# A change to a kernel

A Trainium2 kernel in raw Bass. Each change is traced through the code before it is run; then its result is given, and at the end why.

## The inputs

From the reference program:

~~~python
D_MODEL = 1024
BATCH = 1
SEQ = 256
DEPTH = 1
GRID_W = 64
CTX_LEN = 256
EPS = 1e-6
D_RNN = 1024
LRU_HEADS = 8
LRU_BW = D_RNN // LRU_HEADS
CONV_W = 4
CONV_PAD_L = 2
LRU_C = 8.0
HG_HEADS = 8
HG_DK = 128
HG_DV = 128
HG_WIDTH = HG_HEADS * HG_DK
HG_VW = HG_HEADS * HG_DV
CHUNK = 32
SPLITS = (D_RNN, 2 * D_RNN, 2 * D_RNN + HG_WIDTH, 2 * D_RNN + 2 * HG_WIDTH, 2 * D_RNN + 3 * HG_WIDTH,
          2 * D_RNN + 3 * HG_WIDTH + HG_VW, 2 * D_RNN + 3 * HG_WIDTH + 2 * HG_VW,
          2 * D_RNN + 3 * HG_WIDTH + 2 * HG_VW + D_MODEL)
IN_WIDTH = 2 * D_RNN + 3 * HG_WIDTH + 2 * HG_VW + 2 * D_MODEL
N_GROUPS = 4
EXP_PER_GROUP = 8
N_EXPERTS = N_GROUPS * EXP_PER_GROUP
TOP_K = 2
D_EXPERT = 512
kernel_name = "hybrid_rglru_hgrn2_hmoe_dit_block"
F32 = jnp.float32
~~~

The reference program's inputs, by name, type and shape:

~~~text
x: float32 [1, 256, 1024]
c: float32 [1, 1024]
ctx: float32 [1, 256, 1024]
c_ctx: float32 [1024]
w_mod: float32 [1, 1024, 6144]
b_mod: float32 [1, 6144]
norm1_g: float32 [1, 1024]
w_in: float32 [1, 1024, 9216]
conv_w: float32 [1, 4, 1024]
conv_b: float32 [1, 1024]
lru_wa: float32 [1, 2, 8, 128, 128]
lru_ba: float32 [1, 2, 1024]
lru_wx: float32 [1, 2, 8, 128, 128]
lru_bx: float32 [1, 2, 1024]
lru_lam: float32 [1, 2, 1024]
hg_lb: float32 [2, 1024]
hg_norm_g: float32 [1, 1024]
w_proj_a: float32 [1, 1024, 1024]
w_proj_b: float32 [1, 1024, 1024]
w_out: float32 [1, 1024, 1024]
norm2_g: float32 [1, 1024]
w_rg: float32 [1, 1024, 4]
b_rg: float32 [1, 4]
w_re: float32 [1, 1024, 32]
b_re: float32 [1, 32]
w1: float32 [1, 32, 1024, 512]
w3: float32 [1, 32, 1024, 512]
w2: float32 [1, 32, 512, 1024]
final_g: float32 [1024]
~~~

## The kernel

This version passes the check below. Parts that the changes do not touch are left out, as marked.

~~~python
import concourse.bass as bass
from concourse import mybir
from contextlib import ExitStack
D = 1024
P = 128
KT = D // P
T = 256
GW = 64
ROWS = T // GW
HEADS = 8
CH = 32
NCH = T // CH
MID = CH // 2
EPS = 1e-6
NE = 32
NG = 4
EPG = NE // NG
F = 512
SLOTS = 64
# ... lines 20 to 27 stand in the diff
BIG = 1e30
BLK = {"a": 0, "ay": 1, "q": 2, "ff": 3, "fb": 4, "v": 5, "og": 6, "ga": 7, "gb": 8}
ORDER = ["a", "q", "ay", "ff", "fb", "v", "og", "ga", "gb"]
SHARED = {"ay": "q", "ga": "og"}
V_CW, V_CB, V_BA, V_BX, V_LAM, V_LB, V_HG, V_N1, V_N2 = 0, 4, 5, 7, 9, 11, 13, 14, 15
# ... lines 33 to 39 stand in the diff
A_WMOD = A_WLRU + 512
A_PRO = 7680
A_R = A_WMOD + 4096
A_YA = 6 * SLOT
A_CS = A_YA - 256
A_YB = A_YA + 2048
A_GA = A_YB + 2048
A_GB = A_GA + 2048
A_HT = A_GB + 2048
EDGE = 6
TU = T + 2
# ... lines 51 to 56 stand in the diff
    f32 = mybir.dt.float32
    u32 = mybir.dt.uint32
# ... lines 59 to 61 left out
    AX = mybir.AxisListType
    with ExitStack() as es:
        arena = es.enter_context(nc.sbuf_tensor("arena", [P, ARENA], f32))
        def at(start, *shape):
            n = 1
            for s in shape:
                n *= s
            v = arena[:, start:start + n]
            if len(shape) == 2:
                v = v.rearrange("p (a b) -> p a b", a=shape[0])
            if len(shape) == 3:
                v = v.rearrange("p (a b c) -> p a b c", a=shape[0], b=shape[1])
            return v
        def sb(name, *shape, dt=f32):
            return es.enter_context(nc.sbuf_tensor(name, [P, *shape], dt))
        sems = {}
        def S(name):
            if name not in sems:
                sems[name] = es.enter_context(nc.semaphore(name))
            return sems[name]
        ident = sb("ident", P)
        mean_w = sb("mean_w", P)
        ones = sb("ones", T)
        resets = sb("resets", T)
        causal = [sb("causal_f", P), sb("causal_b", P)]
        before = sb("before", P)
        slot_no = sb("slot_no", SLOTS)
        prows = at(A_T + 5120, 2, P)
        par = sb("par", NV, HEADS)
        par2 = sb("par2", 64)
        quad = sb("quad", 2)
# ... lines 93 to 96 left out
        ssq = sb("ssq", 4)
        rstd = sb("rstd", 4)
        hp = sb("hp", NV)
        etot = sb("etot", 2, NCH)
        w_rt = sb("w_rt", KT, NG + NE)
        b_rt = sb("b_rt", NG + NE)
        spt = sb("spt", 5, 16)
# ... lines 104 to 109 stand in the diff
        bank = [es.enter_context(nc.psum_tensor(f"bank{i}", [P, 512], f32)) for i in range(8)]
        PJ = [bank[0], bank[1]]
        GT = [bank[2], bank[3]]
        TB, KB, AB, OB = bank[4:8]
# ... lines 114 to 116 left out
        wmod = at(A_WMOD, KT, 512)
        wpro = [at(A_PRO + 4096 * i, KT, 512) for i in range(4)]
        csil = at(A_CS, KT, 2, 16)
# ... lines 120 to 156 left out
        xr = at(A_HT, 2, D)
        x1 = at(A_HT + 2048, 2, D)
# ... lines 159 to 197 stand in the diff
        o += 4 * COLS
        cnt, key, pos, cap, over, start, end, lift = (at(o + NE * i, NE) for i in range(8))
        o += 8 * NE
        ids_f = at(o, COLS)
# ... lines 202 to 219 stand in the diff
        def arrived(u):
            return 16 * sum(UNITS[v][1] for v in range(u % 2, u + 1, 2))
        def per_expert(v, n):
            return v.rearrange("p t (e s) -> p t e s", e=n)
        ACC = [[bank[0], bank[1]], [bank[2], bank[3]]]
        UX, VY, CY, GX = bank[4:8]
# ... lines 226 to 231 stand in the diff
        wpa_v, wpb_v, wo_v = (w[0].rearrange("(k p) n -> p k n", p=P) for w in (w_proj_a, w_proj_b, w_out))
        w1_v, w3_v, w2_v = (w[0].rearrange("e (p k) n -> e p (k n)", p=P) for w in (w1, w3, w2))
        rows = [(conv_w[0], 4), (conv_b, 1), (lru_ba[0], 2), (lru_bx[0], 2), (lru_lam[0], 2), (hg_lb, 2),
                (hg_norm_g, 1), (norm1_g, 1), (norm2_g, 1)]
        def this(h, d=None):
            return h + 2 if d is None else 2 * h + d + 3
        def last(h, d=None):
            return h + 1 if d is None else 2 * h + d + 1
        def chunks(v):
# ... lines 241 to 247 stand in the diff
                     " ig_out tz_out ln_out aa_out exps_out ec_out e4_out e1_out kdT_out sqrt_out g_out lc_out w_out prod_k prod_q att_out fac_out lv_out q0_out scan_out iu_out b_out kdc_out qe3_out ra_mm ix_mm").split()
        MOE_SEMS = "m1 m3 mtc mtg hotc sh gm ctc gtc hw".split()
# ... lines 250 to 252 left out
        def _(sp):
# ... lines 254 to 257 left out
            for i in PRO_ORDER:
                sp.dma_start(wpro[i], wm_v[:, :, 512 * i:512 * i + 512]).then_inc(S(f"pro_in{i}"), 16)
            def head_loads(h, first):
                for n, used in zip(ORDER, ("a", "q", "q", "ff", "fb", "v", "og", "og", "gb")):
# ... lines 262 to 265 left out
                    sp.dma_start(wblk[n], wi_v[:, :, bass.ds(BLK[n] * D + h * P, P)]).then_inc(S("in_" + SHARED.get(n, n)), 16)
# ... lines 267 to 284 left out
            def proj_loads(m, b, first):
# ... lines 286 to 289 left out
                mm = m if isinstance(m, int) else 2 * m + b
# ... lines 291 to 304 left out
            sp.wait_ge(S("gb_mm"), this(HEADS - 1))
            for t in range(2):
                sp.dma_start(xr[:, t, :], x_cm[32 * t:32 * t + 32]).then_inc(S("xr_in"), 16)
            sp.dma_start(fin_g, final_g[None, :].to_broadcast([P, D])).then_inc(S("xr_in"), 16)
            src = {"w1": w1_v, "w3": w3_v, "w2": w2_v}
            def free(u, kind):
                if kind == "w2":
                    sp.wait_ge(S("my"), this(u, 1))
                else:
                    sp.wait_ge(S({"w1": "m1", "w3": "m3"}[kind]), this(u))
            def chosen(column):
                return sp.value_load(ids_i[0:1, column], min_val=0, max_val=NE - 1)
            for n, (at_u, k, b) in enumerate(LOADS):
                c0, wide = UNITS[at_u]
# ... lines 319 to 326 stand in the diff
                    experts = [c0 + i if c0 < FIXED else chosen(slice(c0 + i, c0 + i + 1)) for i in range(wide)]
                if n >= len(RING):
                    free(*LOADS[n - len(RING)][:2])
                sp.dma_start(wslot(k, b, at_u), src[k][experts[b]]).then_inc(S(f"in_{k}_{at_u % 2}"), 16)
            sp.wait_ge(S("items_ready"), 1)
# ... lines 332 to 345 stand in the diff
                i = pool.memset(const[:], 1.0)
            i.then_inc(S("consts"), 1)
# ... lines 348 to 351 left out
            keep(ident[:], 0, [[1, P]], -1, ALU.is_equal).then_inc(S("ident_set"), 1)
# ... lines 353 to 356 left out
            keep(causal[1][:], 0, [[-1, P]], 1).then_inc(S("consts"), 1)
# ... lines 358 to 406 left out
        def _(pe):
            mm = pe.matmul
# ... lines 409 to 416 left out
            pe.transpose(bank[7][:, P:P + 64], prows[0:64, 1, :], ident[0:64, 0:64]).then_inc(S("par_T"), 1)
# ... lines 418 to 426 left out
            def mod_rows(dst, w):
                for k in range(KT):
                    r = 32 * (k % 4)
# ... lines 430 to 438 stand in the diff
                pe.wait_ge(S(f"pro_in{i}"), 16)
                mod_rows(bank[2 + n], wpro[i]).then_inc(S("pro_rows"), 1)
# ... lines 441 to 447 stand in the diff
            pro_sums(0)
            pro_rows(1)
# ... lines 450 to 460 left out
            with pe.Fori(0, HEADS) as h:
# ... lines 462 to 465 left out
                def loaded(n, times=1):
                    pe.wait_ge(S("in_" + n), (h + 1) * (16 * times))
# ... lines 468 to 512 left out
                def outputs(d):
# ... lines 514 to 516 left out
                    for t in range(2):
                        s = slice(P * t, P * t + P)
                        mm(OB[:, s], vv[:, t, :], att[d][:, t, :], start=d == 0 and t == 0, stop=False,
                           skip_group_check=True)
# ... lines 521 to 523 left out
                    mm(OB[:, 0:T], far[d][:, 0, :], q0[d], start=False, stop=d == 1,
                       skip_group_check=True).then_inc(S("inter_mm"), 1)
                loaded("a")
                pe.wait_ge(S("ig_out"), last(h, 1))
                down_k(GT[1][:, 0:EDGE + T], W("a"), h_edge_x).then_inc(S("a_mm"), 1)
# ... lines 529 to 531 left out
                down_k(PJ[1][:, T:], W("ay"), h_x).then_inc(S("q_mm"), 1)
                loaded("ff")
                pe.wait_ge(S("gb_out"), last(h))
                down_k(PJ[0][:], W("ff"), h_all).then_inc(S("ff_mm"), 1)
                gate_products(0)
                loaded("fb")
                pe.wait_ge(S("ay_out"), this(h))
# ... lines 539 to 548 stand in the diff
                    i = down_k(PJ[0][:, P * t:P * t + P], lambda k: h_ct[:, k, EDGE + P * t:EDGE + P * t + P], W("v"))
                i.then_inc(S("v_mm"), 1)
                decayed_keys_T(0)
                loaded("og", 2)
                pe.wait_ge(S("fb_out"), this(h))
                down_k(PJ[1][:, 0:T], W("og"), h_x)
                decayed_keys_T(1)
                down_k(PJ[1][:, T:], W("ga"), h_x, end=KT - LATE)
# ... lines 557 to 563 stand in the diff
                down_k(PJ[0][:, 0:T], W("gb"), h_x, end=KT - LATE)
                outputs(1)
                down_k(PJ[0][:, 0:T], W("gb"), h_x, first=KT - LATE).then_inc(S("gb_mm"), 1)
                pe.wait_ge(S("osq_out"), this(h))
                pe.wait_ge(S("att_out"), this(h, 1))
                mm(AB[:, 0:T], mean_w[:], osq, start=True, stop=True).then_inc(S("rms_mm"), 1)
# ... lines 570 to 642 left out
            pe.wait_ge(S("sel_out"), 1)
# ... lines 644 to 646 left out
            mm(bank[0][:, NE:2 * NE], before[:], sel[:, 1, :], start=False, stop=True).then_inc(S("rank_mm"), 1)
            mm(bank[1][:, 0:NE], ones[:, 0:P], sel[:, 0, :], start=True, stop=False)
            mm(bank[1][:, 0:NE], ones[:, 0:P], sel[:, 1, :], start=False, stop=True).then_inc(S("rank_mm"), 1)
            def gather(half):
                for k in range(4):
                    kt = 4 * half + k
                    for t in range(2):
# ... lines 654 to 688 stand in the diff
                for t in range(2):
                    i = pe.transpose(CY[:, P * t:P * t + P], hotw[:, t, :], ident[:])
                i.then_inc(S("mtc"), 1)
                pe.wait_ge(S("gm"), this(q))
# ... lines 693 to 706 stand in the diff
                gather(half)
            for at_u, (_, n) in enumerate(UNITS):
                unit(at_u, at_u, n, (str(at_u % 2), arrived(at_u)))
# ... lines 710 to 717 stand in the diff
            r0 = 0
            for v, n in rows:
# ... lines 720 to 724 left out
            for t in range(4):
                act.wait_ge(S("x_in" if t < 2 else "ctx_in"), 32)
                A(junk[:, t, :], tok[:, t, :], ACT.Square, accum_out=ssq[:, t:t + 1]).then_inc(S("ssq_out"), 1)
            act.wait_ge(S("ms_out"), 1)
            A(rstd[:], rstd[:], ACT.Sqrt).then_inc(S("rms_out"), 1)
# ... lines 730 to 736 left out
            def rows_part(n):
                act.wait_ge(S("pro_rows"), n + 1 + n // 2)
                A(wpro[PRO_ORDER[n]][:, 0, :], bank[2 + n][:], ACT.Copy).then_inc(S("pro_part"), 1)
# ... lines 740 to 760 left out
            with act.Fori(0, HEADS) as h:
# ... lines 762 to 810 left out
                exps(0)
                forget(1, PJ[1], "fb_mm", "fb_out")
# ... lines 813 to 820 stand in the diff
                A(vv.rearrange("p a b -> p (a b)"), PJ[0][:], ACT.Copy).then_inc(S("v_out"), 1)
                def keys_out(d):
                    act.wait_ge(S("kdt_mm"), this(h, d))
                    act.wait_ge(S("att_mm"), last(h, d))
                    A(kdT[d].rearrange("p a b -> p (a b)"), (TB, KB)[d][:, 0:T], ACT.Copy).then_inc(S("kdT_out"), 1)
                keys_out(0)
                keys_out(1)
                act.wait_ge(S("og_mm"), this(h))
# ... lines 829 to 831 left out
                for d in range(2):
                    act.wait_ge(S("w_out"), this(h, d))
                    A(tz[d], tz[d], ACT.Sqrt, scale=2.0).then_inc(S("sqrt_out"), 1)
                act.wait_ge(S("inter_mm"), this(h, 1))
                act.wait_ge(S("rms_mm"), last(h))
                A(osq, OB[:, 0:T], ACT.Square).then_inc(S("osq_out"), 1)
                act.wait_ge(S("rms_mm"), this(h))
                act.wait_ge(S("on_out"), last(h))
                A(orr, AB[:, 0:T], ACT.Sqrt, bias=eps_t[:, 0:1]).then_inc(S("orms_out"), 1)
                act.wait_ge(S("gb_mm"), this(h))
                A(s_gb[:, h, :], PJ[0][:, 0:T], ACT.Sigmoid).then_inc(S("gb_out"), 1)
            def square(t, hf):
                act.wait_ge(S("x1_out"), 2 * t + hf + 1)
                s = slice(512 * hf, 512 * hf + 512)
                A(junk2[:, t, s], x1[:, t, s], ACT.Square, accum_out=ssq[:, 2 * hf + t:2 * hf + t + 1]).then_inc(S("ssq_out"), 1)
            def x1T_copy(t, hf):
                act.wait_ge(S("x1_T"), 2 * t + hf + 1)
                A(x1T[:, 4 * hf:4 * hf + 4, P * t:P * t + P],
                  bank[(6, 2)[t] + hf][:].rearrange("p (k n) -> p k n", k=4), ACT.Copy).then_inc(S("x1T_out"), 1)
# ... lines 851 to 853 left out
            x1T_copy(0, 1)
            square(1, 0)
# ... lines 856 to 862 stand in the diff
                A(xn[:, t, :].rearrange("q (k p) -> q p k", p=P), x1[:, t, :].rearrange("q (p k) -> q p k", p=P),
                  ACT.Identity, scale=rstd[:, t:t + 1]).then_inc(S("xn_out"), 1)
# ... lines 865 to 869 left out
            A(mod_pk.rearrange("p a b -> p (a b)"), bank[6][:, 0:2 * 8], ACT.Copy).then_inc(S("x1T_out"), 1)
            act.wait_ge(S("x1T_out"), 4)
            def xg_out(half, g):
                act.wait_ge(S("mx"), this(g, half))
                for k in range(4):
                    kt = 4 * half + k
                    i = A(xg[:, kt, :], (GX if half else UX)[:, P * k:P * k + P], ACT.Identity,
                          scale=mod_pk[:, 1, kt:kt + 1], bias=mod_pk[:, 0, kt:kt + 1])
# ... lines 878 to 884 stand in the diff
                act.wait_ge(S("mtc"), this(q))
                act.wait_ge(S("mc"), last(q, 1))
                A(ct.rearrange("p a b -> p (a b)"), CY[:, 0:2 * P], ACT.Copy).then_inc(S("ctc"), 1)
# ... lines 888 to 907 stand in the diff
            class Chain:
                def __init__(self, name, base=0, per=None):
                    self.sem, self.base, self.n, self.per = S(name), base, 0, per
                def __call__(self, ins):
                    self.n += 1
                    ins.then_inc(self.sem, 1)
                    dve.wait_ge(self.sem, self.base + self.n)
            serial = Chain("serial_step")
# ... lines 916 to 923 left out
            cp(par2[:], bank[7][:, P:P + 64]).then_inc(S("par_copy"), 1)
# ... lines 925 to 929 left out
            dve.wait_ge(S("ssq_out"), 4)
# ... lines 931 to 941 left out
            acc = spt[:, 0, :]
# ... lines 943 to 953 left out
            for step, k0 in ((1, 0), (2, 4)):
# ... lines 955 to 959 left out
                part = lambda v: v.rearrange("p (a m s) -> p a m s", a=2, s=2)[:, :, ks, :]
                b_part = par2[:, 0:16].rearrange("p (a m) -> p a m", a=2)[:, :, ks]
                flat = modA[:].rearrange("p m s -> p (m s)")
# ... lines 963 to 976 left out
            dve.wait_ge(S("h_ct_out"), 1)
            cp(h_ct[:, :, 0:3], h_ct[:, :, EDGE + T:EDGE + T + 3])
# ... lines 979 to 985 stand in the diff
                    return hp[:, v:v + 1]
                dve.wait_ge(S("aa_out"), last(h, 1))
                dve.wait_ge(S("yb_out"), last(h))
                cp(hp[:], par[:, :, h]).then_inc(S("hp_out"), 1)
                dve.wait_ge(S("hp_out"), this(h))
                dve.wait_ge(S("a_out"), this(h))
# ... lines 992 to 994 left out
                for n, k in enumerate((2, 0, 1, 3)):
                    for dst, window in parts:
                        if n == 0:
                            i = ts(dst, window(k), col(V_CW + k), col(V_CB), ALU.mult, ALU.add)
                        else:
                            i = stt(dst, window(k), col(V_CW + k), dst, ALU.mult, ALU.add)
# ... lines 1001 to 1011 stand in the diff
                    dve.wait_ge(S("kdc_out"), last(h, d))
                    link(ts(gg[d], gg[d], col(V_OML), col(V_LBV), ALU.mult, ALU.add))
                    ts(kk[d], gg[d], -1.0, 1.0, ALU.mult, ALU.add).then_inc(S("g_out"), 1)
                def logs(d):
# ... lines 1016 to 1030 left out
                    tt(d4[d].rearrange("p (c s) -> p c s", s=CH),
                       lc[:, :, tot:tot + 1].to_broadcast([P, NCH, CH]), lc, ALU.subtract).then_inc(S("lc_out"), 1)
# ... lines 1033 to 1159 left out
            dve.wait_ge(S("xr_in"), 48)
            for t in range(2):
                if t:
                    dve.wait_ge(S("gate_mm"), 3)
                    tt(b_rt[:], b_rt[:], bank[2][:, 0:NG + NE], ALU.add).then_inc(S("rt_prep"), 1)
                for hf in range(2):
                    dve.wait_ge(S("wo_mm"), 2 * t + hf + 1)
                    s = slice(512 * hf, 512 * hf + 512)
                    link(tt(x1[:, t, s], bank[(4, 0)[t] + hf][:], gate1[:, s], ALU.mult))
                    tt(x1[:, t, s], x1[:, t, s], xr[:, t, s], ALU.add).then_inc(S("x1_out"), 1)
            dve.wait_ge(S("x1_T"), 4)
            cp(x1T[:, 4:8, P:], bank[3][:].rearrange("p (k n) -> p k n", k=4)).then_inc(S("x1T_out2"), 1)
            dve.wait_ge(S("ssq_out"), 8)
# ... lines 1173 to 1179 stand in the diff
            for t in range(2):
                i = stt(lg[:, t, :], bank[5][:, 64 * t:64 * t + NG + NE], rstd[:, t:t + 1], b_rt[:], ALU.mult, ALU.add)
# ... lines 1182 to 1186 left out
            tt(rt_g[:, :, 1, :], lgg, bc(R(0), NG), ALU.subtract).then_inc(S("rt_sub"), 1)
# ... lines 1188 to 1205 left out
            link(dve.tensor_reduce(R(4), rt[:, 4], AX.X, ALU.max))
            link(tt(rt[:, 5], rt[:, 4], bc(R(4), NE), ALU.is_equal))
# ... lines 1208 to 1213 stand in the diff
            link(ts(R(7), R(6), 1.0, None, ALU.add))
            link(dve.reciprocal(R(7), R(7)))
            link(tt(R(8), R(7), R(2), ALU.mult))
# ... lines 1217 to 1263 stand in the diff
            cp(ck[:, :, 0:FIXED], cw[:, :, 0:FIXED])
            dve.wait_ge(S("rank_mm"), 2)
# ... lines 1266 to 1274 left out
            cp(ids_i[:, 0:NE], ids_f[:, 0:NE]).then_inc(S("ids_ready"), 1)
            weighted(0, 2, 0)
            dve.wait_ge(S("hw"), this(0))
# ... lines 1278 to 1284 left out
            dve.wait_ge(S("hw"), this(1))
            one_hots(FIXED, 4, 2)
            extra = slot_no[:, TOP:TOP + N_EXTRA]
# ... lines 1288 to 1291 left out
            for m in range(1, T // SLOTS):
                link(stt(over, key, float(SLOTS * m), over, ALU.is_gt, ALU.add))
            link(dve.tensor_tensor_scan(end, ones[:, 0:NE], over, float(TOP), ALU.mult, ALU.add))
            link(tt(start, end, over, ALU.subtract))
            link(stt(lift, start, float(SLOTS), cap, ALU.mult, ALU.subtract))
            tt(table[:, 0:N_EXTRA, :], along(start, N_EXTRA), down_(extra, NE), ALU.is_le)
            link(tt(picked, along(end, N_EXTRA), down_(extra, NE), ALU.is_gt))
            link(tt(picked, picked, table[:, 0:N_EXTRA, :], ALU.mult))
            gated(1)
            rows_y(1)
            weighted(FIXED, 4, 2)
            dve.wait_ge(S("hw"), this(2))
            one_hots(FIXED + 4, 4, 3)
# ... lines 1305 to 1314 left out
            cp(ids_i[:, NE:], ids_f[:, NE:]).then_inc(S("items_ready"), 1)
            gated(2)
            rows_y(2)
            for q in range(3, NU):
# ... lines 1319 to 1325 stand in the diff
            n_pairs = dve.value_load(n_i[0:1, 0:1], min_val=TOP // 2, max_val=(TOP + N_EXTRA) // 2)
            with dve.Fori(0, n_pairs) as p:
                q = p + NU
                weighted(p * 2 + C_ITEM, 2, q)
                dve.wait_ge(S("hw"), this(q))
# ... lines 1331 to 1352 stand in the diff
def kernel(**inputs):
    import numpy as np
# ... lines 1355 to 1366 left out
~~~

## The check

Each version is built for the chip and then run in the instruction-level simulator with its race detector on. The run must end, and the outputs must be finite and agree with the reference within bounds. A version can fail by a data race, a semaphore race, a deadlock, NaN or inf, wrong values, a read of memory that it has not written, or a refusal by the build. The simulator fills memory that was never written with NaN and refuses most reads of bytes that still belong to an earlier tile. The race detector takes semaphore waits and drains, with what follows from them, as order. Queue order serves between TensorE's matmuls and transposes, except in the row-tile case below; on another engine it does not order a compute instruction's write after an earlier compute instruction's read, whatever the distance. It also counts as data races, when nothing orders them, two engines on one PSUM bank and 32-partition quadrant, reads included; two matmuls from different row tiles of one tiling mode into one bank and quadrant; and two Pool instructions in which different Q7 cores both read or both write the same 16 partitions, the cores being counted from each operand's start partition. A wait on an engine's compute instruction covers its earlier compute instructions. Most reads of SBUF or PSUM bytes last written under another tensor's name are refused, padding included.

## Change 1, to the kernel above

~~~diff
--- before.py
+++ after.py
@@ -20,8 +20,9 @@
 NARROW = 32
 FIXED = 4
 TOP = 4
-UNITS = [(e, 2) for e in range(0, FIXED, 2)] + [(c0, 4) for c0 in range(FIXED, NE - TOP, 4)]
+UNITS = [(e, 2) for e in range(0, FIXED, 2)] + [(c0, 4) for c0 in range(FIXED, NE - TOP - 4, 4)]
 NU = len(UNITS)
+C_LAST = NE - TOP - 4
 C_ITEM = NE - TOP
 N_EXTRA = 16
 COLS = NE + N_EXTRA + 2
@@ -33,7 +34,6 @@
 V_NSP, V_PSP, V_LBV, V_OML = 16, 18, 20, 21
 NV = 22
 SLOT = 4096
-RING = (1, 2, 3, 4, 5, 6, 0, 7)
 PRO_ORDER = (0, 2, 1, 3)
 A_WBLK = 0
 A_WLRU = 9 * 1024
@@ -51,6 +51,7 @@
 A_MG = A_HT + KT * (EDGE + 2 * T)
 A_T = A_MG + 2048
 ARENA = A_T + 11784
+RING = tuple(SLOT * i for i in (1, 2, 3, 4, 5, 6, 0)) + (A_T, 7 * SLOT, A_HT)
 def build(nc, x, c, ctx_in, c_ctx, w_mod, b_mod, norm1_g, w_in, conv_w, conv_b, lru_wa, lru_ba, lru_wx, lru_bx,
           lru_lam, hg_lb, hg_norm_g, w_proj_a, w_proj_b, w_out, norm2_g, w_rg, b_rg, w_re, b_re,
           w1, w3, w2, final_g, out):
@@ -104,6 +105,7 @@
         ids_i = sb("ids_i", COLS, dt=i32)
         n_i = sb("n_i", 1, dt=i32)
         eps_t = sb("eps_t", 1)
+        sd = sb("sd", 2)
         zeros = sb("zeros", NCH)
         cw = sb("cw", 2, NE)
         octet = sb("octet", 8)
@@ -159,39 +161,36 @@
         gate1, gate2, fin_g = (at(A_T + 8192 + 1024 * j, D) for j in range(3))
         spread = at(A_T + 11264, 240)
         turned = at(A_T + 11504, KT, 2 * 8)
-        mod_pk = at(A_T + 11632, 2, KT)
         diag = at(A_HT + 3072, KT, P)
         w_sh = at(A_HT + 3072, KT, NG + NE)
         m1 = [at(A_HT + 2048 + 512 * b, T) for b in range(2)]
         m2 = [at(A_HT + 2048 + 512 * b + 256, T) for b in range(2)]
         junk2 = at(A_GB, 2, D)
-        res = at(A_T, D)
         xn = at(A_MG, 2, D)
         x1T = at(A_GA, KT, T)
-        xg = at(A_HT, KT, 2 * SLOTS)
-        o = A_T + 2048
+        o = A_T + SLOT
+        xg = at(o, KT, P)
+        o += 1024
         hot = at(o, 2, P)
         o += 256
         hotw = at(o, 2, P)
         o += 256
-        ct = at(o, 2, P)
-        o += 256
+        rt = at(o - 256, 12, 2, NE)
         sh = at(o, F)
         o += 512
+        ct = at(o, 2, P)
+        lg = at(o, 2, NG + NE)
+        rt_g = at(o + 72, 2, 4, NG)
+        rcol = at(o + 104, 16, 2)
+        o += 256
         gm = at(o, F)
+        order = at(o, NE - FIXED, NE)
         o += 512
         gT = at(o, 4, P)
         o += 512
         ys = at(o, 2, F)
+        table = at(o, NE, NE)
         o += 1024
-        lg = at(o, 2, NG + NE)
-        o += 72
-        rt_g = at(o, 2, 4, NG)
-        o += 32
-        rt = at(o, 12, 2, NE)
-        o += 12 * 64
-        rcol = at(o, 16, 2)
-        o += 32
         rank = at(o, 2, NE)
         o += 2 * NE
         rk, ck = (at(o + 2 * COLS * i, 2, COLS) for i in range(2))
@@ -202,18 +201,22 @@
         o += COLS
         n_f = at(o, 10)
         o += 10
-        picked = at(o, N_EXTRA, NE)
-        o += N_EXTRA * NE
-        assert o <= A_T + 8192
-        table = at(A_HT + 1024, NE, NE)
-        order = at(A_T + 1024, NE - FIXED, NE)
-        ring = [at(SLOT * s, SLOT) for s in RING]
+        mod_pk = at(o, 2, KT)
+        o += 2 * KT
+        assert o <= A_T + 9216
+        picked = at(A_T + 11264, N_EXTRA, NE)
+        dev = at(A_T + 11264, 2, P)
+        ring = [at(o, SLOT) for o in RING]
         KINDS = ("w1", "w3", "w2")
         LOADS = [(u, k, b) for u, (_, n) in enumerate(UNITS) for k in KINDS for b in range(n)]
         PLACE = {load: i % len(RING) for i, load in enumerate(LOADS)}
+        LOOP, LAST = NU, NU + 1
+        n_loop = [(len(LOADS) + i) % len(RING) for i in range(6)]
+        n_last = [(len(LOADS) + 6 + i) % len(RING) for i in range(len(RING) - 6)]
+        n_last = (2 * (n_last + n_loop))[:12]
+        PLACE.update({(LOOP, k, b): n_loop[2 * i + b] for i, k in enumerate(KINDS) for b in range(2)})
+        PLACE.update({(LAST, k, b): n_last[4 * i + b] for i, k in enumerate(KINDS) for b in range(4)})
         def wslot(kind, b, u):
-            if u == NU:
-                return ring[(len(LOADS) + 2 * KINDS.index(kind) + b) % len(RING)]
             return ring[PLACE[u, kind, b]]
         def wtile(kind, b, u):
             return wslot(kind, b, u).rearrange("p (k n) -> p k n", n=D if kind == "w2" else F)
@@ -226,6 +229,7 @@
         cm = "(r c) d -> c r d"
         x_cm = x[0].rearrange(cm, r=ROWS)
         out_cm = out[0].rearrange(cm, r=ROWS)
+        by_row = lambda v: v.rearrange("q (k p) -> q p k", p=P)
         wi_v = w_in[0].rearrange("(k p) n -> p k n", p=P)
         wm_v = w_mod[0].rearrange("(k p) n -> p k n", p=P)
         lru_v = [[w[0, d].rearrange("h i j -> i h j") for w in (lru_wa, lru_wx)] for d in range(2)]
@@ -241,7 +245,7 @@
             return v.rearrange("p (c s) -> p c s", s=CH)
         def per_chunk(v):
             return v.unsqueeze(2).to_broadcast([P, v.shape[1], CH])
-        HEAD_SEMS = ("a_mm q_mm ff_mm fb_mm v_mm og_mm gb_mm mod_mm modr_mm rms_mm a_out sq_out ay_out ff_out fb_out "
+        HEAD_SEMS = ("a_mm q_mm ff_mm fb_mm v_mm og_mm gb_mm mod_mm rms_mm a_out sq_out ay_out ff_out fb_out "
                      "v_out og_out ga_out gb_out osq_out orms_out hp_out conv_out qs_out ya_out mod_out modr_out on_out "
                      "yb_out").split()
         DIR_SEMS = ("kdt_mm att_mm inter_mm rg_out "
@@ -319,8 +323,12 @@
                 if n == 5:
                     sp.wait_ge(S("proj_mm1"), KT // 2)
                 if n == 7:
+                    sp.wait_ge(S("wo_mm"), 4)
+                if n == 8:
                     sp.wait_ge(S("rt_mm"), 1)
                     sp.wait_ge(S("ssq_out"), 8)
+                if n == 9:
+                    sp.wait_ge(S("xn_out"), 2)
                 if k == "w1" and b == 0:
                     if c0 == FIXED:
                         sp.wait_ge(S("ids_ready"), 1)
@@ -332,14 +340,33 @@
             n_pairs = sp.value_load(n_i[0:1, 0:1], min_val=TOP // 2, max_val=(TOP + N_EXTRA) // 2)
             with sp.Fori(0, n_pairs) as p:
                 experts = [chosen(bass.ds(p * 2 + (C_ITEM + b), 1)) for b in range(2)]
-                for k in KINDS:
-                    free(p + (NU - 1), "w2" if k == "w2" else "w3")
+                for k, freed in zip(KINDS, ("w1", "w3", "w2")):
+                    free(p + (NU - 1), freed)
                     for b in range(2):
-                        sp.dma_start(wslot(k, b, NU), src[k][experts[b]]).then_inc(S(f"in_{k}_0"), 16)
-            for t in range(2):
-                sp.wait_ge(S("y_out"), t + 1)
-                sp.dma_start(out_cm[32 * t:32 * t + 32], xn[:, t, :]).then_inc(S("stored"), 16)
-            sp.wait_ge(S("stored"), 32)
+                        sp.dma_start(wslot(k, b, LOOP), src[k][experts[b]]).then_inc(S(f"in_{k}_0"), 16)
+            experts = [chosen(slice(C_LAST + b, C_LAST + b + 1)) for b in range(4)]
+            taken = {place: k for (u, k, b), place in PLACE.items() if u == LOOP}
+            for k in KINDS:
+                for half in range(2 if k == "w2" else 1):
+                    for b in range(4):
+                        place = PLACE[LAST, k, b]
+                        if half == 0 and place in taken:
+                            free(n_pairs + (NU - 1), taken[place])
+                        elif half == 0 and k == "w2":
+                            free(n_pairs + NU, "w1")
+                        if half == 0:
+                            taken.pop(place, None)
+                        if k == "w2":
+                            part = slice(2 * D * half, 2 * D * half + 2 * D)
+                            sp.dma_start(wslot(k, b, LAST)[:, part], src[k][experts[b]][:, part]).then_inc(
+                                S("in_tail" if half else "in_w2_1"), 16)
+                        else:
+                            sp.dma_start(wslot(k, b, LAST), src[k][experts[b]]).then_inc(S(f"in_{k}_1"), 16)
+            for hf in range(2):
+                s = slice(512 * hf, 512 * hf + 512)
+                sp.wait_ge(S("y_out"), hf + 1)
+                sp.dma_start(out_cm[0:32, :, s], xn[:, 0, s]).then_inc(S("stored"), 16)
+            sp.wait_ge(S("stored"), 64)
         @block.gpsimd
         def _(pool):
             for const in (ident, resets, causal[0], causal[1], before, ones):
@@ -430,9 +457,10 @@
                     i = mm(dst[r:r + 32, :], csil[:, k].rearrange("p s r -> p (s r)"), w[:, k, :],
                            start=k < 4, stop=k >= 4)
                 return i
-            def mod_sums(dst, n, rows_):
+            def mod_sums(dst, picks, rows_):
+                n = picks.shape[1]
                 for m in range(4):
-                    i = mm(dst[:, n * m:n * m + n], rows_[:, P * m:P * m + P], quad[:, 0:n], start=True, stop=True)
+                    i = mm(dst[:, n * m:n * m + n], rows_[:, P * m:P * m + P], picks, start=True, stop=True)
                 return i
             def pro_rows(n):
                 i = PRO_ORDER[n]
@@ -441,7 +469,7 @@
             def pro_sums(n):
                 i = PRO_ORDER[n]
                 pe.wait_ge(S("pro_part"), n + 1)
-                return mod_sums(bank[6 + n // 2][:, 8 * i:8 * i + 8], 2, wpro[i][:, 0, :])
+                return mod_sums(bank[6 + n // 2][:, 8 * i:8 * i + 8], quad[:], wpro[i][:, 0, :])
             pe.wait_ge(S("csil_out"), 1)
             pro_rows(0)
             turn_tokens(0, 4)
@@ -539,10 +567,6 @@
                 pe.wait_ge(S("qs_out"), this(h))
                 down_k(PJ[1][:], W("fb"), h_all).then_inc(S("fb_mm"), 1)
                 gate_products(1)
-                loaded("wmod")
-                pe.wait_ge(S("osq_out"), last(h))
-                pe.wait_ge(S("on_out"), last(h))
-                mod_rows(OB, wmod).then_inc(S("modr_mm"), 1)
                 loaded("v")
                 pe.wait_ge(S("ff_out"), this(h))
                 for t in range(4):
@@ -557,7 +581,9 @@
                 attention(0)
                 down_k(PJ[1][:, T:], W("ga"), h_x, first=KT - LATE).then_inc(S("og_mm"), 1)
                 pe.wait_ge(S("modr_out"), this(h))
-                mod_sums(OB, 1, wmod[:, 0, :]).then_inc(S("mod_mm"), 1)
+                pe.wait_ge(S("osq_out"), last(h))
+                pe.wait_ge(S("on_out"), last(h))
+                mod_sums(OB, ones[:, 0:1], wmod[:, 0, :]).then_inc(S("mod_mm"), 1)
                 attention(1)
                 outputs(0)
                 loaded("gb")
@@ -654,35 +680,44 @@
                         i = mm((GX if half else UX)[:, P * k:P * k + P], xn[:, t, P * kt:P * kt + P],
                                hot[:, t, :], start=t == 0, stop=t == 1)
                 i.then_inc(S("mx"), 1)
-            def up(acc, kind, u, n):
+            def up(acc, kind, u, n, g=None):
                 w = P // n
                 for k in range(KT):
+                    if g is not None and k % 4 == 0:
+                        pe.wait_ge(S("xgc"), this(g, k // 4))
                     for b in range(n):
                         i = mm(acc[w * b:w * b + w, :], xg[:, k, w * b:w * b + w],
                                wtile(kind, b, u)[:, k, :], start=k == 0, stop=k == KT - 1)
                 return i
-            def down(acc, hf, u, n):
+            def down(acc, hf, u, n, rows_=range(F // P)):
                 w = P // n
-                for f in range(F // P):
+                for f in rows_:
                     for b in range(n):
                         i = mm(acc[w * b:w * b + w, :], gT[:, f, w * b:w * b + w],
                                wtile("w2", b, u)[:, f, 512 * hf:512 * hf + 512], start=f == 0, stop=f == F // P - 1)
-                i.then_inc(S("my"), 1)
-            def combine(q, first=False):
+                return i
+            def combine(q, u, sem="mc"):
                 pe.wait_ge(S("ctc"), this(q))
                 for hf in range(2):
                     pe.wait_ge(S("ysc"), this(q, hf))
                     for t in range(2):
-                        i = mm(ACC[t][hf][:], ct[:, t, :], ys[:, hf, :], start=first, stop=False,
+                        i = mm(ACC[t][hf][:], ct[:, t, :], ys[:, hf, :], start=u == 0, stop=False,
                                skip_group_check=True)
-                        if hf:
-                            i.then_inc(S("mc"), 1)
-            def unit(u, q, n, loaded):
-                pe.wait_ge(S("xgc"), this(q, 1))
+                        if hf or sem != "mc":
+                            i.then_inc(S(sem), 1)
+            def add_x1():
+                pe.wait_ge(S("dev_out"), 1)
+                for t in range(2):
+                    for hf in range(2):
+                        mm(ACC[t][hf][:], dev[:, t, :], by_row(xn[:, t, :])[:, 64 * hf:64 * hf + 64, :], start=False,
+                           stop=False, skip_group_check=True)
+            def ups(u, q, g, n, loaded):
                 pe.wait_ge(S("in_w1_" + loaded[0]), loaded[1])
-                up(UX, "w1", u, n).then_inc(S("m1"), 1)
+                up(UX, "w1", u, n, g).then_inc(S("m1"), 1)
                 if u > 0:
-                    combine(q - 1, u == 1)
+                    combine(q - 1, u - 1)
+                if u == 3:
+                    add_x1()
                 pe.wait_ge(S("in_w3_" + loaded[0]), loaded[1])
                 up(VY, "w3", u, n).then_inc(S("m3"), 1)
                 pe.wait_ge(S("hw"), this(q))
@@ -693,14 +728,16 @@
                 for f in range(F // P):
                     i = pe.transpose(GX[:, P * f:P * f + P], gm[:, P * f:P * f + P], ident[:])
                 i.then_inc(S("mtg"), 1)
+            def unit(u, q, n, loaded):
+                ups(u, q, q, n, loaded)
                 pe.wait_ge(S("hotc"), q + 3)
                 gather(0)
                 pe.wait_ge(S("gtc"), this(q))
                 gather(1)
                 pe.wait_ge(S("in_w2_" + loaded[0]), loaded[1])
-                down(VY, 0, u, n)
+                down(VY, 0, u, n).then_inc(S("my"), 1)
                 pe.wait_ge(S("ctc"), this(q))
-                down(CY, 1, u, n)
+                down(CY, 1, u, n).then_inc(S("my"), 1)
             pe.wait_ge(S("hotc"), 2)
             pe.wait_ge(S("xn_out"), 2)
             for half in range(2):
@@ -710,8 +747,23 @@
             pe.wait_ge(S("items_ready"), 1)
             n_pairs = pe.value_load(n_i[0:1, 0:1], min_val=TOP // 2, max_val=(TOP + N_EXTRA) // 2)
             with pe.Fori(0, n_pairs) as p:
-                unit(NU, p + NU, 2, ("0", p * 32 + (arrived(NU - 2 + NU % 2) + 32)))
-            combine(n_pairs + (NU - 1))
+                unit(LOOP, p + NU, 2, ("0", p * 32 + (arrived(NU - 1) + 32)))
+            q = n_pairs + NU
+            pe.wait_ge(S("xgc"), this(q, 1))
+            pe.wait_ge(S("hotc"), q + 3)
+            for half in range(2):
+                gather(half)
+            loaded = arrived(NU - 2) + 64
+            ups(LAST, q, q + 1, 4, ("1", loaded))
+            pe.wait_ge(S("gtc"), this(q))
+            pe.wait_ge(S("ctc"), this(q))
+            pe.wait_ge(S("in_w2_1"), loaded)
+            for hf in range(2):
+                down((VY, CY)[hf], hf, LAST, 4, range(2))
+            pe.wait_ge(S("in_tail"), 64)
+            for hf in range(2):
+                down((VY, CY)[hf], hf, LAST, 4, range(2, 4)).then_inc(S("my"), 1)
+            combine(q, LAST, "sum_mm")
         @block.scalar
         def _(act):
             A = act.activation
@@ -813,8 +865,6 @@
                 gates(1)
                 logs(1)
                 exps(1)
-                act.wait_ge(S("modr_mm"), this(h))
-                A(wmod[:, 0, :], OB[:], ACT.Copy).then_inc(S("modr_out"), 1)
                 act.wait_ge(S("v_mm"), this(h))
                 act.wait_ge(S("zero_set"), 1)
                 act.wait_ge(S("inter_mm"), last(h, 1))
@@ -856,7 +906,7 @@
             x1T_copy(1, 0)
             square(1, 1)
             act.wait_ge(S("ms_out"), 2)
-            A(rstd[:, 0:2], rstd[:, 0:2], ACT.Sqrt).then_inc(S("rms_out"), 1)
+            A(sd[:], rstd[:, 0:2], ACT.Sqrt).then_inc(S("rms_out"), 1)
             act.wait_ge(S("rstd_out"), 1)
             act.wait_ge(S("wo_mm"), 4)
             for t in range(2):
@@ -878,7 +928,7 @@
                 i.then_inc(S("xgc"), 1)
             for half in range(2):
                 xg_out(half, 0)
-            def hidden(q):
+            def hidden(q, more=True):
                 act.wait_ge(S("m1"), this(q))
                 act.wait_ge(S("gm"), last(q))
                 A(sh, UX[:], ACT.Silu).then_inc(S("sh"), 1)
@@ -888,20 +938,32 @@
                 act.wait_ge(S("mtg"), this(q))
                 act.wait_ge(S("my"), last(q, 1))
                 A(gT.rearrange("p a b -> p (a b)"), GX[:], ACT.Copy).then_inc(S("gtc"), 1)
-                act.wait_ge(S("m3"), this(q))
-                xg_out(0, q + 1)
-                xg_out(1, q + 1)
+                if more:
+                    act.wait_ge(S("m3"), this(q))
+                    xg_out(0, q + 1)
+                    xg_out(1, q + 1)
             for q in range(NU):
                 hidden(q)
             act.wait_ge(S("items_ready"), 1)
             n_pairs = act.value_load(n_i[0:1, 0:1], min_val=TOP // 2, max_val=(TOP + N_EXTRA) // 2)
             with act.Fori(0, n_pairs) as p:
                 hidden(p + NU)
-            act.wait_ge(S("x1_out"), 5)
-            for t in range(2):
-                A(xn[:, t, :], x1[:, t, :], ACT.Square, accum_out=ssq[:, t:t + 1]).then_inc(S("ssq_out"), 1)
+            q = n_pairs + NU
+            for half in range(2):
+                xg_out(half, q + 1)
+            hidden(q, False)
+            A(ssq[:, 0:1], eps_t[:, 0:1], ACT.Sqrt)
+            for hf in range(2):
+                for t in range(2):
+                    act.wait_ge(S("sum_mm"), 2 * hf + t + 1)
+                    A(junk2[:, t, 512 * hf:512 * hf + 512], ACC[t][hf][:], ACT.Square,
+                      accum_out=ssq[:, 2 * hf + t:2 * hf + t + 1]).then_inc(S("ssq_out"), 1)
             act.wait_ge(S("ms_out"), 3)
-            A(rstd[:, 0:2], rstd[:, 0:2], ACT.Sqrt).then_inc(S("rms_out"), 1)
+            A(sd[:], rstd[:, 0:2], ACT.Sqrt).then_inc(S("rms_out"), 1)
+            for hf in range(2):
+                s = slice(512 * hf, 512 * hf + 512)
+                act.wait_ge(S("y_out"), hf + 3)
+                act.dma_start(out_cm[32:64, :, s], xn[:, 1, s]).then_inc(S("stored"), 16)
         @block.vector
         def _(dve):
             cp, tt, ts, stt = dve.tensor_copy, dve.tensor_tensor, dve.tensor_scalar, dve.scalar_tensor_tensor
@@ -979,7 +1041,7 @@
             cp(h_ct[:, :, 3:EDGE], h_ct[:, :, EDGE + 2 * T - 3:]).then_inc(S("edges_out"), 1)
             dve.wait_ge(S("par_done"), 1)
             dve.wait_ge(S("zero_set"), 1)
-            N_STEP = 13
+            N_STEP = 20
             with dve.Fori(0, HEADS) as h:
                 link = Chain("head_step", h * N_STEP)
                 def col(v):
@@ -1001,11 +1063,25 @@
                     if n < 3:
                         link(i)
                 i.then_inc(S("conv_out"), 1)
+                def mod_products(first, end):
+                    dve.wait_ge(S("in_wmod"), (h + 1) * 16)
+                    acc = wmod[:, 0, :]
+                    for k in range(first, end):
+                        c_k = csil[:, k, 0, 0:1]
+                        if k == 0:
+                            i = ts(acc, acc, c_k, None, ALU.mult)
+                        else:
+                            i = stt(acc, wmod[:, k, :], c_k, acc, ALU.mult, ALU.add)
+                        if k < KT - 1:
+                            link(i)
+                    return i
+                mod_products(0, KT // 2)
                 dve.wait_ge(S("sq_out"), this(h))
                 dve.wait_ge(S("ay_out"), this(h))
                 dve.wait_ge(S("prod_q"), last(h, 1))
                 dve.wait_ge(S("qe3_out"), last(h, 1))
                 tt(qs, PJ[1][:, 0:T], sq, ALU.mult).then_inc(S("qs_out"), 1)
+                mod_products(KT // 2, KT).then_inc(S("modr_out"), 1)
                 def forget(d):
                     dve.wait_ge(S(("ff_out", "fb_out")[d]), this(h))
                     dve.wait_ge(S("prod_q"), last(h, d))
@@ -1173,7 +1249,7 @@
             link(tt(rstd[:, 0:2], ssq[:, 0:2], ssq[:, 2:4], ALU.add))
             ts(rstd[:, 0:2], rstd[:, 0:2], 1.0 / D, EPS, ALU.mult, ALU.add).then_inc(S("ms_out"), 1)
             dve.wait_ge(S("rms_out"), 2)
-            dve.reciprocal(rstd[:, 0:2], rstd[:, 0:2]).then_inc(S("rstd_out"), 1)
+            dve.reciprocal(rstd[:, 0:2], sd[:]).then_inc(S("rstd_out"), 1)
             dve.wait_ge(S("rstd_out"), 1)
             dve.wait_ge(S("rt_mm"), 1)
             dve.wait_ge(S("rt_prep"), 4)
@@ -1208,6 +1284,46 @@
             tt(R(6), R(4), R(3), ALU.subtract).then_inc(S("rt_sub"), 1)
             first_of(rt[:, 5], rt[:, 7], rt[:, 6])
             tt(rt[:, 8], rt[:, 3], rt[:, 7], ALU.add).then_inc(S("sel_out"), 1)
+            dve.wait_ge(S("sel_out"), 1)
+            dve.wait_ge(S("rank_mm"), 1)
+            link(stt(rt[:, 11], bank[0][:, 0:2 * NE].rearrange("p (t n) -> p t n", t=2), 1.0, rt[:, 8],
+                     ALU.add, ALU.mult))
+            ts(rank, rt[:, 11], 1.0, None, ALU.subtract)
+            link(ts(rk[:, :, 0:FIXED], rt[:, 11, :, 0:FIXED], 1.0, None, ALU.subtract))
+            def one_hots(c0, n, g):
+                w = P // n
+                dve.wait_ge(S("mx"), last(g, 1))
+                for e in range(n):
+                    i = tt(per_expert(hot, n)[:, :, e, :], slot_no[:, 0:w].unsqueeze(1).to_broadcast([P, 2, w]),
+                           rk[:, :, bass.ds(c0 + e, 1)].to_broadcast([P, 2, w]), ALU.is_equal)
+                i.then_inc(S("hotc"), 1)
+            def weighted(c0, n, q, g=None):
+                w = P // n
+                dve.wait_ge(S("hotc"), (q if g is None else g) + 2)
+                dve.wait_ge(S("mtc"), last(q))
+                for e in range(n):
+                    i = tt(per_expert(hotw, n)[:, :, e, :], per_expert(hot, n)[:, :, e, :],
+                           ck[:, :, bass.ds(c0 + e, 1)].to_broadcast([P, 2, w]), ALU.mult)
+                i.then_inc(S("hw"), 1)
+            def gated(q):
+                dve.wait_ge(S("m3"), this(q))
+                dve.wait_ge(S("sh"), this(q))
+                dve.wait_ge(S("mtg"), last(q))
+                in_fours = lambda v: v.rearrange("s (p f) -> s p f", f=F // P)
+                tt(by_row(gm), in_fours(sh), in_fours(VY[:]), ALU.mult).then_inc(S("gm"), 1)
+            def rows_y(q):
+                dve.wait_ge(S("mc"), last(q, 1))
+                for hf in range(2):
+                    dve.wait_ge(S("my"), this(q, hf))
+                    tt(ys[:, hf, :], (CY if hf else VY)[:], gate2[:, 512 * hf:512 * hf + 512], ALU.mult).then_inc(S("ysc"), 1)
+            e_no = slot_no[:, 0:NE]
+            along = lambda v, n: v.unsqueeze(1).to_broadcast([P, n, v.shape[1]])
+            down_ = lambda v, n: v.unsqueeze(2).to_broadcast([P, v.shape[1], n])
+            def sums(dst, hits, v):
+                n = hits.shape[1]
+                link(tt(table[:, 0:n, :], hits, along(v, n), ALU.mult))
+                return dve.tensor_reduce(dst, table[:, 0:n, :], AX.X, ALU.add)
+            one_hots(0, 2, 0)
             dve.wait_ge(S("rt_exp"), 2)
             link(dve.tensor_reduce(R(1), rt_g[:, :, 1, :], AX.X, ALU.add))
             link(dve.reciprocal(R(2), R(1)))
@@ -1217,47 +1333,7 @@
             link(tt(R(9), R(8), R(6), ALU.mult))
             link(tt(rt[:, 9], rt[:, 3], bc(R(8), NE), ALU.mult))
             link(tt(rt[:, 10], rt[:, 7], bc(R(9), NE), ALU.mult))
-            tt(cw[:], rt[:, 9], rt[:, 10], ALU.add)
-            dve.wait_ge(S("sel_out"), 1)
-            dve.wait_ge(S("rank_mm"), 1)
-            link(stt(rt[:, 11], bank[0][:, 0:2 * NE].rearrange("p (t n) -> p t n", t=2), 1.0, rt[:, 8],
-                     ALU.add, ALU.mult))
-            link(ts(rk[:, :, 0:FIXED], rt[:, 11, :, 0:FIXED], 1.0, None, ALU.subtract))
-            def one_hots(c0, n, g):
-                w = P // n
-                dve.wait_ge(S("mx"), last(g, 1))
-                for e in range(n):
-                    i = tt(per_expert(hot, n)[:, :, e, :], slot_no[:, 0:w].unsqueeze(1).to_broadcast([P, 2, w]),
-                           rk[:, :, bass.ds(c0 + e, 1)].to_broadcast([P, 2, w]), ALU.is_equal)
-                i.then_inc(S("hotc"), 1)
-            def weighted(c0, n, q):
-                w = P // n
-                dve.wait_ge(S("hotc"), q + 2)
-                dve.wait_ge(S("mtc"), last(q))
-                for e in range(n):
-                    i = tt(per_expert(hotw, n)[:, :, e, :], per_expert(hot, n)[:, :, e, :],
-                           ck[:, :, bass.ds(c0 + e, 1)].to_broadcast([P, 2, w]), ALU.mult)
-                i.then_inc(S("hw"), 1)
-            def gated(q):
-                dve.wait_ge(S("m3"), this(q))
-                dve.wait_ge(S("sh"), this(q))
-                dve.wait_ge(S("mtg"), last(q))
-                by_row = lambda v: v.rearrange("s (p f) -> s p f", f=F // P)
-                tt(gm.rearrange("s (f p) -> s p f", p=P), by_row(sh), by_row(VY[:]), ALU.mult).then_inc(S("gm"), 1)
-            def rows_y(q):
-                dve.wait_ge(S("mc"), last(q, 1))
-                for hf in range(2):
-                    dve.wait_ge(S("my"), this(q, hf))
-                    cp(ys[:, hf, :], (CY if hf else VY)[:]).then_inc(S("ysc"), 1)
-            e_no = slot_no[:, 0:NE]
-            along = lambda v, n: v.unsqueeze(1).to_broadcast([P, n, v.shape[1]])
-            down_ = lambda v, n: v.unsqueeze(2).to_broadcast([P, v.shape[1], n])
-            def sums(dst, hits, v):
-                n = hits.shape[1]
-                link(tt(table[:, 0:n, :], hits, along(v, n), ALU.mult))
-                return dve.tensor_reduce(dst, table[:, 0:n, :], AX.X, ALU.add)
-            one_hots(0, 2, 0)
-            ts(rank, rt[:, 11], 1.0, None, ALU.subtract)
+            link(tt(cw[:], rt[:, 9], rt[:, 10], ALU.add))
             dve.memset(rk[:, :, COLS - 2:], -1.0)
             dve.memset(ck[:, :, COLS - 2:], 0.0)
             dve.memset(ids_f, 0.0)
@@ -1319,7 +1395,11 @@
                 c0, n = UNITS[q]
                 weighted(c0, n, q)
                 dve.wait_ge(S("hw"), this(q))
-                one_hots(c0 + n, 4 if q + 1 < NU else 2, q + 1)
+                one_hots(*((c0 + n, 4) if q + 1 < NU else (C_ITEM, 2)), q + 1)
+                if q == 3:
+                    for t in range(2):
+                        i = ts(dev[:, t, :], ident[:], sd[:, t:t + 1], None, ALU.mult)
+                    i.then_inc(S("dev_out"), 1)
                 gated(q)
                 rows_y(q)
             dve.wait_ge(S("items_ready"), 1)
@@ -1331,22 +1411,21 @@
                 one_hots(p * 2 + (C_ITEM + 2), 2, q + 1)
                 gated(q)
                 rows_y(q)
+            q = n_pairs + NU
+            one_hots(C_LAST, 4, q + 1)
+            weighted(C_LAST, 4, q, q + 1)
+            gated(q)
+            rows_y(q)
+            dve.wait_ge(S("ssq_out"), 12)
+            link(tt(rstd[:, 0:2], ssq[:, 0:2], ssq[:, 2:4], ALU.add))
+            ts(rstd[:, 0:2], rstd[:, 0:2], 1.0 / D, EPS, ALU.mult, ALU.add).then_inc(S("ms_out"), 1)
+            dve.wait_ge(S("rms_out"), 3)
+            link(dve.reciprocal(rstd[:, 0:2], sd[:]))
+            dve.wait_ge(S("xr_in"), 48)
             for t in range(2):
-                dve.wait_ge(S("mc"), this(n_pairs + (NU - 1), t))
                 for hf in range(2):
                     s = slice(512 * hf, 512 * hf + 512)
-                    i = tt(res[:, s], ACC[t][hf][:], gate2[:, s], ALU.mult)
-                link(i)
-                link(tt(x1[:, t, :], x1[:, t, :], res, ALU.add))
-            link = serial
-            dve.memset(ssq[:], 0.0).then_inc(S("x1_out"), 1)
-            dve.wait_ge(S("ssq_out"), 10)
-            ts(rstd[:, 0:2], ssq[:, 0:2], 1.0 / D, EPS, ALU.mult, ALU.add).then_inc(S("ms_out"), 1)
-            dve.wait_ge(S("rms_out"), 3)
-            link(dve.reciprocal(rstd[:, 0:2], rstd[:, 0:2]))
-            dve.wait_ge(S("xr_in"), 48)
-            for t in range(2):
-                stt(xn[:, t, :], x1[:, t, :], rstd[:, t:t + 1], fin_g, ALU.mult, ALU.mult).then_inc(S("y_out"), 1)
+                    stt(xn[:, t, s], ACC[t][hf][:], rstd[:, t:t + 1], fin_g[:, s], ALU.mult, ALU.mult).then_inc(S("y_out"), 1)
 _INS = ['x', 'c', 'ctx', 'c_ctx', 'w_mod', 'b_mod', 'norm1_g', 'w_in', 'conv_w', 'conv_b', 'lru_wa', 'lru_ba',
         'lru_wx', 'lru_bx', 'lru_lam', 'hg_lb', 'hg_norm_g', 'w_proj_a', 'w_proj_b', 'w_out', 'norm2_g', 'w_rg',
         'b_rg', 'w_re', 'b_re', 'w1', 'w3', 'w2', 'final_g']
~~~

### Trace

1. Hunks in order.
 - Constants: `UNITS` loses one four-wide unit; `C_LAST` added. `RING` becomes ten offsets, three of them new: `A_T`, `7 * SLOT`, `A_HT`.
 - `sd` added. `xg`, `rt`, `lg`, `rt_g`, `rcol`, `order`, `table`, `picked`, `mod_pk` move; `res` removed; `dev` added.
 - `PLACE` gains LOOP and LAST entries.
 - `modr_mm` removed.
 - SP: waits at n = 7, 8, 9; loop frees; a LAST load sequence with `in_tail`; output stores split.
 - PE: `mod_rows(OB, wmod)` removed, `mod_sums` takes `ones`; `up` waits `xgc` by half; `down` in parts; `add_x1`; LAST unit after the loop.
 - ACT: `modr_out` copy removed; `sd`; `hidden(q, False)`; squares read ACC; two stores.
 - DVE: `mod_products`, `N_STEP` 20; `one_hots(0, 2, 0)` moved ahead of the `cw` computation; `rows_y` multiplies by gate2; `dev`; new tail.

2. Sizes. NE = 32, so `range(4, 24, 4)` gives five fours and NU = 7. LOADS = 2·6 + 5·12 = 72. A_HT = 32768, A_MG = 36912, A_T = 38960. The A_HT slot ends at 36864, below A_MG. The `7 * SLOT` slot is 28672..32768, covering x1T and junk2.

3. Is the LOOP ring reuse sound? Unit 6 is loads 60..71: w1 at 0..3, w3 at 4..7, w2 at 8, 9, 0, 1. `n_loop` = 2..7. Loop w1 (2, 3) frees on m1 of unit 6, w3 (4, 5) on m3, and w2 (6, 7, formerly w3) on `my`, which follows m3. For p = 1 and beyond each kind refills its own places under its own wait.

4. Is the LAST reuse sound? `n_last` = 8, 9, 0, 1 | 2, 3, 4, 5 | 6, 7, 8, 9. Its w1 has no wait, but the p = 0 wait on `my` for unit 6 covers those places. Its w3 waits m1, then m3, of the last pair. Its w2 waits `my` for 6 and 7, and m1 of LAST for 8 and 9. `loaded` = arrived(5) + 64 = 224, on semaphores that units 1, 3, 5 fill to 160. LOOP uses 224 + 32 on parity 0, matching units 0, 2, 4, 6. The counts agree.

5. Does the last group line up? The final loop trip prefetches a dummy group q = n_pairs + 7. PE waits `xgc` for it and hotc q + 3, then gathers group q + 1. ACT takes it through `xg_out(half, q + 1)`, and `up` waits `this(g, k // 4)`. DVE's `weighted(C_LAST, 4, q, q + 1)` waits hotc q + 3. These counts meet.

6. Is the residual right? `dev` = diag(sd) and xn = x1·rstd in permuted order; `by_row` undoes the permutation, 64·8 = 512 columns a half. The product is x1. `sd` is written before `rms_out` 2 and rewritten only at the end. The algebra holds.

7. Do the new head instructions hold? `mod_products` links seven of its eight steps. Adding seven to 13 gives 20, which agrees with `N_STEP`. `mod_sums` contracts with a column of ones, and OB is guarded by the moved `osq_out` and `on_out` waits.

8. The new layout, relative to A_T:
 - xg 4096..5120, hot 5120..5376, hotw 5376..5632.
 - rt = `at(o - 256, 12, 2, NE)`: 5376..6144.
 - sh 5632..6144, ct 6144..6400 (with lg, rt_g, rcol inside).
 - gm 6400..6912, gT to 7424, order 6400..7296.
 - ys 7424..8448, with table on the same 1024 columns.
 - rank, rk, ck, counts, ids, n_f and mod_pk end at 9044, inside the 9216 assert. gate1 (8192..9216) is dead by then, since `square(1, 1)` waits x1_out 4.

9. rt rows are 64 columns, so rows 4..11 are exactly sh. Can ACT write sh while DVE still uses rt? DVE now runs `one_hots(0, 2, 0)` (hotc to 2) and only afterwards
 `link(tt(rt[:, 9], rt[:, 3], bc(R(8), NE), ALU.mult))`,
 `link(tt(rt[:, 10], rt[:, 7], bc(R(9), NE), ALU.mult))` and `link(tt(cw[:], rt[:, 9], rt[:, 10], ALU.add))`.
 Row 9 is 5952..6016, inside sh.

10. What holds ACT back? `hidden(0)`: `act.wait_ge(S("m1"), this(0))`, `act.wait_ge(S("gm"), last(0))`, then `A(sh, UX[:], ACT.Silu)`. `gm` at last(0) = 1 is the starting credit, whose setting is not printed. m1 comes from PE after hotc 2, xn_out 2, the gathers, `xgc` and `in_w1_0`. PE's `hw` wait stands after m1 and m3. `rt_exp` orders ACT before DVE only. So in the printed lines nothing carries the completion of the `cw` step to ACT's write of sh. DVE's accesses to rt rows 7, 9 and 10 are unordered with that write. The Trainium skill's architecture page says the engines run in parallel and synchronize only through semaphores. This is a data race on SBUF; the old layout kept rt apart from sh.

11. hotw over rt rows 0..3: `weighted(0, 2, 0)` is DVE work after the linked `cw` step. ct over rcol is written by ACT after mtc, which follows hw. Both close.

12. table over ys: after `dve.wait_ge(S("hw"), this(1))` and `one_hots(FIXED, 4, 2)`, DVE writes `table[:, 0:N_EXTRA, :]`, 512 columns, which is ys half 0, before `gated(1)`. The group 0 rows in ys are read by PE in `combine(0, ...)`, after m1 of unit 1. `one_hots(FIXED, 4, 2)` waits only for group 1's gathers, issued in unit 0, before that read. The mc wait is in `rows_y(1)`, later. The call of `rows_y(0)` is in lines left out (1278 to 1284 by its place); if it stands there, these bytes are also overwritten before use. The writes inside `sums` use the same bytes.

13. Tail: the DVE stores to xn wait `ssq_out` 12, so ACT's reads of the ACC banks are finished, and PE's reads of xn precede sum_mm. junk2 over ring slot 8 is written after sum_mm, hence after the last w2 read.

14. Forecast: the ring, the semaphore counts and the algebra hold. The overlay of sh on rt, together with the earlier `one_hots`, leaves ACT's first Silu unordered with DVE's routing-weight steps on any schedule, since the detector works from waits. It is met in the first expert unit. The table/ys overlay is a second race, met soon after, and may also spoil values. A data race is expected first. The remaining doubt is a wait inside lines left out.

Verdict before the run: it fails with a data race (chance of passing: 7 in 100).

### Result

The version failed with a data race.

~~~text
RaceCondition: Single-core race (core 0)
WRITE(arena) without proper synchronization with prior op READ(arena) which is DVE instruction #734, but this WRITE is only synchronized with DVE instructions through #726.
Prior Instruction I-3638 : DVE TensorTensor wait:S[serial_step]>=56 out=[dt.float32@arena_set+44976:[[50744, 128], [1, 64]]] in=[dt.float32@arena_set+44784:[[50744, 128], [1, 64]], dt.float32@arena_set+45226:[[50744, 128], [1, 2], [0, 32]]] op=AluOpType.mult  update:S[serial_step]++1
Current Instruction I-2859 : ACT Activation wait:S[gm]>=1 out=[dt.float32@arena_set+44592:[[50744, 128], [1, 512]]] in=[dt.float32@bank4_set:[[512, 128], [1, 512]], 0, 1, 0] func=ActivationFunctionType.Silu  update:S[sh]++1
~~~

## Trying a fix

Steps 9 and 10: I-2859 writes `sh` (44592..45104); I-3638 reads `rt` row 7 (44784) and writes row 10 (44976). The `hw` wait holds the first Silu until those steps end. Step 12's `table`/`ys` overlay gets `mc` waits, covering likely left-out `sums` calls too.

~~~diff
--- before.py
+++ after.py
@@ -943,4 +943,5 @@
                     xg_out(0, q + 1)
                     xg_out(1, q + 1)
+            act.wait_ge(S("hw"), this(0))
             for q in range(NU):
                 hidden(q)
@@ -1361,4 +1362,5 @@
             dve.wait_ge(S("hw"), this(1))
             one_hots(FIXED, 4, 2)
+            dve.wait_ge(S("mc"), last(1, 1))
             extra = slot_no[:, TOP:TOP + N_EXTRA]
             link(ts(cap, pos, float(FIXED + TOP), float(SLOTS - NARROW), ALU.is_lt, ALU.mult))
@@ -1379,4 +1381,5 @@
             dve.wait_ge(S("hw"), this(2))
             one_hots(FIXED + 4, 4, 3)
+            dve.wait_ge(S("mc"), last(2, 1))
             link(sums(ids_f[:, NE:NE + N_EXTRA], picked, e_no))
             for t in range(2):
~~~

`weighted(0, 2, 0)` follows the linked `cw` step and needs no Silu, so the ACT wait should not deadlock. Each `mc` wait asks for a combine whose inputs DVE should already have supplied, likely with `rows_y(0)` in the left-out lines, so `table` no longer overwrites live `ys`. No space or increment changes. The remaining doubt is how left-out lines use `order`, `table` and `rt`, and whether a further fault was hidden; passing is somewhat likelier than not. Chance of passing: 62 in 100.

The patched version failed with a data race.

~~~text
RaceCondition: Single-core race (core 0)
WRITE(ssq) without proper synchronization with prior op WRITE(ssq) which is Activation instruction #473, but this WRITE is only synchronized with Activation instructions through #472.
Prior Instruction I-3086 : ACT Activation out=[dt.float32@ssq_set:[[4, 128], [1, 1]]] in=[dt.float32@eps_t_set:[[1, 128], [1, 1]], 0, 1, 0] func=ActivationFunctionType.Sqrt 
Current Instruction I-3088 : ACT Activation wait:S[sum_mm]>=1 out=[dt.float32@arena_set+30720:[[50744, 128], [1, 512]], dt.float32@ssq_set:[[4, 128], [1, 1]]] in=[dt.float32@bank0_set:[[512, 128], [1, 512]], 0, 1, 0] func=ActivationFunctionType.Square  update:S[ssq_out]++1
~~~

### A second try, on top of the first

The first fault is gone: the run now reaches the tail, where a second fault that it hid shows. I-3086 is the change's added line `A(ssq[:, 0:1], eps_t[:, 0:1], ACT.Sqrt)`; it carries no increment. I-3088, the first tail Square, writes column 0 of `ssq` too, through `accum_out`. Its wait, `sum_mm` at 1, comes from PE, whose last news of ACT precedes I-3086, so ACT is covered through #472 and the Sqrt is #473. Queue order on ACT does not settle two writes. The Sqrt's result is never used, so its output needs a place whose next write is ordered. `sd` column 0 serves: the next ACT write to `sd` waits `ms_out` 3, which follows `ssq_out` 12 and so covers I-3086. A further count on `ssq_out` would shift DVE's wait.

~~~diff
--- before.py
+++ after.py
@@ -954,5 +954,5 @@
                 xg_out(half, q + 1)
             hidden(q, False)
-            A(ssq[:, 0:1], eps_t[:, 0:1], ACT.Sqrt)
+            A(sd[:, 0:1], eps_t[:, 0:1], ACT.Sqrt)
             for hf in range(2):
                 for t in range(2):
~~~

The old contents of `sd` are no longer needed: DVE reads them into `dev` before `gated(3)`, and ACT's later `gm` waits cover that read. The final Sqrt rewrites both columns before `reciprocal` reads them after `rms_out` 3. No count or space changes. The Squares write four separate columns of `ssq`, and the message lists no read of `ssq` among their inputs. What remains is an unseen fault in the last stores or in the values. Chance of passing: 80 in 100.

The patched version passed the check.

The pass bears out the `hw` wait and the move of the unused Sqrt's output to `sd`; the patched version was not run on a chip. Both cure their faults. The two `mc` waits, which no run tested alone, rest on left-out lines for `rows_y(0)` and further `sums` calls; the first patch's context prints the `sums` call after the second wait. With them DVE's extra-expert steps wait for `combine`. Separate columns for `rt` and `table` would remove the overlays, but step 8's layout ends at 9044 of the 9216 columns that the assert allows, so room would have to be found elsewhere.

## Why change 1 failed

The deciding rule is the check's: on SBUF only waits and drains, with what follows from them, order two engines; the Trainium skill's architecture page also calls unsynchronised access a real hazard. Before the change `rt` had its own columns and the weights preceded `one_hots`. The second fault's rule: two writes by ACT to one place also need such an order. Whether a chip's long matmul path would hide the first race was not run.

The trace in hindsight. Steps 8 to 10 decided the first fault. The layout, the ring places, 72 loads, 224 and the seven links recount correctly. Step 1 is false in calling three of the ten ring offsets new: `7 * SLOT` was already in the old `RING` through its eighth entry, 7, so only `A_T` and `A_HT` are new. The slip does not touch the verdict.

The trace missed the second fault. Step 13 follows the tail's `xn`, the ACC banks and `junk2`, but not `ssq`, which the added Sqrt and the first Square both write. The fault shows only in the first try's run.

Step 12's race was reported by no run: the patched version puts `mc` waits before the later uses of `table`, so it does not settle whether they were needed. Step 12 rested on left-out lines for `rows_y(0)`, and step 10 for the `gm` starting credit, which the message's wait at 1 fits without proving.

To carry over. When a change overlays two scratch buffers, or moves the signal that starts a writer of shared bytes, list every access to those bytes that the signal does not cover and look for a wait or drain, or what follows from one, that orders it with the new writer. Give an added instruction whose result is unused the same check: its output is still a write.
